# A change to a kernel

A Trainium2 kernel in Tile for eight cores. Each change is traced through the code before it is run; then its result is given, and at the end why.

## The inputs

From the reference program:

~~~python
D_MODEL = 1024
BATCH = 1
SEQ = 1024
DEPTH = 1
D_MIX = D_MODEL
D_PLE = 256
DA = D_MIX // 2
HA = 4
DA_V = DA // HA
DA_QK = DA_V // 2
DB = D_MIX - DA
HB = 16
DB_H = DB // HB
D_IN = 3 * DA + 3 * DB
GRID_W = 64
WIN_R = 8
WIN_C = 16
Q_COLS = 16
K_COLS = 32
ROPE_THETA = 10000.0
EPS = 1e-6
Q_BLOCK = 128
NEG = -1e30
N_GROUPS = 4
EXPERTS_PER_GROUP = 8
N_EXPERTS = N_GROUPS * EXPERTS_PER_GROUP
TOP_K = 2
D_EXPERT = 512
MOE_BLOCK = 128
kernel_name = 'hybrid_diffattn_natten_hmoe_encoder'
_drawn_inputs = setup_float32
def setup_float32(seed: int = 0) -> dict:
    key = jax.random.key(0)
    ks = jax.random.split(key, 25)
    f = jnp.float32
    def nrm(k, shape, scale):
        return jax.random.normal(k, shape, f) * scale
    return {
        'x': nrm(ks[0], (BATCH, SEQ, D_MODEL), 1.0),
        'p': nrm(ks[1], (DEPTH, BATCH, SEQ, D_PLE), 1.0),
        'g_mix': 1.0 + nrm(ks[2], (DEPTH, D_MODEL), 0.02),
        'w_in': nrm(ks[3], (DEPTH, D_MODEL, D_IN), D_MODEL ** -0.5),
        'g_qa': 1.0 + nrm(ks[4], (DEPTH, DA_QK), 0.02),
        'g_ka': 1.0 + nrm(ks[5], (DEPTH, DA_QK), 0.02),
        'lam_q1': nrm(ks[6], (DEPTH, DA_QK), 0.1),
        'lam_k1': nrm(ks[7], (DEPTH, DA_QK), 0.1),
        'lam_q2': nrm(ks[8], (DEPTH, DA_QK), 0.1),
        'lam_k2': nrm(ks[9], (DEPTH, DA_QK), 0.1),
        'g_sub': 1.0 + nrm(ks[10], (DEPTH, DA_V), 0.02),
        'g_qb': 1.0 + nrm(ks[11], (DEPTH, DB_H), 0.02),
        'g_kb': 1.0 + nrm(ks[12], (DEPTH, DB_H), 0.02),
        'rpb': nrm(ks[13], (DEPTH, HB, 2 * WIN_R - 1, 2 * WIN_C - 1), 0.1),
        'w_out': nrm(ks[14], (DEPTH, D_MIX, D_MODEL), D_MIX ** -0.5),
        'g_ffn': 1.0 + nrm(ks[15], (DEPTH, D_MODEL), 0.02),
        'w_rg': nrm(ks[16], (DEPTH, D_MODEL, N_GROUPS), D_MODEL ** -0.5),
        'w_re': nrm(ks[17], (DEPTH, D_MODEL, N_EXPERTS), D_MODEL ** -0.5),
        'w1': nrm(ks[18], (DEPTH, N_EXPERTS, D_MODEL, D_EXPERT), D_MODEL ** -0.5),
        'w3': nrm(ks[19], (DEPTH, N_EXPERTS, D_MODEL, D_EXPERT), D_MODEL ** -0.5),
        'w2': nrm(ks[20], (DEPTH, N_EXPERTS, D_EXPERT, D_MODEL), D_EXPERT ** -0.5),
        'g_plg': 1.0 + nrm(ks[21], (DEPTH, D_MODEL), 0.02),
        'w_plg': nrm(ks[22], (DEPTH, D_MODEL, D_MODEL), D_MODEL ** -0.5),
        'w_ple': nrm(ks[23], (DEPTH, D_PLE, D_MODEL), D_PLE ** -0.5),
        'g_ple': 1.0 + nrm(ks[24], (DEPTH, D_MODEL), 0.02),
    }
def setup_float32(seed=0):
    import zlib
    import numpy as np
    out = dict(_drawn_inputs(seed))
    spreads = {}
    factors = {'g_qa': 2.833,
     'g_ka': 2.73,
     'lam_q1': 2.759,
     'lam_k2': 6.179,
     'g_sub': 3.119,
     'g_qb': 8.0,
     'g_kb': 8.0,
     'rpb': 3.666,
     'g_ffn': 2.73,
     'g_plg': 26.718,
     'g_ple': 25.192}
    for name, (base, spread) in spreads.items():
        noise = np.random.default_rng([zlib.crc32(name.encode()), seed]).standard_normal(out[name].shape)
        drawn = base * np.exp(spread * noise) if base else spread * noise
        out[name] = __import__('jax').numpy.asarray(drawn.astype(out[name].dtype))
    for name, factor in factors.items():
        out[name] = (out[name] * factor).astype(out[name].dtype)
    return out
def setup_inputs():
    return {k: jnp.asarray(v).astype(jnp.bfloat16) for k, v in setup_float32(0).items()}
~~~

## The kernel

This version passes the check below. Parts that the changes do not touch are left out, as marked.

~~~python
import numpy as np
import concourse.bass as bass
import concourse.tile as tile
from concourse import mybir
from concourse.libnrt import PhysicalAddress, get_dma_mask_from_physical, logical_to_physical_core_id
from concourse.kernels.custom_comms import mesh
from concourse.kernels.custom_comms.operand import DstId, remote_transfer
F32, F16, BF16 = mybir.dt.float32, mybir.dt.float16, mybir.dt.bfloat16
U32, I32 = mybir.dt.uint32, mybir.dt.int32
ACT = mybir.ActivationFunctionType
ALU = mybir.AluOpType
AX = mybir.AxisListType
GROUP = [list(range(8))]
EPS = 1e-6
NEG = -1e30
CAP = 96
MORE = (1024 - 1) // CAP
LAM_INIT = 0.2
def input_shard_spec():
    ax = ("core_a", "core_b", "hbm")
    return {
        "w1": (None, ax, None, None),
        "w3": (None, ax, None, None),
        "w2": (None, ax, None, None),
    }
def consts():
    inv = 10000.0 ** (-np.arange(0, 64, 2, dtype=np.float32) / np.float32(64))
    ang = np.arange(1024, dtype=np.float32)[:, None] * inv[None, :].astype(np.float32)
    cos, sin = np.cos(ang), np.sin(ang)
    rope = np.concatenate([cos, cos, -sin, sin], axis=1).astype(np.float32)
    rope = rope.reshape(8, 128, 128).transpose(1, 0, 2).copy()
    e = np.zeros((32, 64, 64), np.float32)
    kc = np.arange(64)[:, None]
    qc = np.arange(64)[None, :]
    cs = np.clip(qc - 8, 0, 48)
    valid = (kc >= cs) & (kc < cs + 16)
# ... lines 37 to 42 left out
    tri = np.triu(np.ones((128, 128), np.float32))
    return rope, e2, ident, tri
NEAR = (0, 1, 2, 4)
def send_to_first(tc, tcc, parts):
    for arm in tc.SwitchCoreId([mybir.EngineType.Pool]):
        me = arm.logical % 8
        pd = logical_to_physical_core_id(arm.logical - me, arm.node_id_4, trn_type="TRN2")
        free = get_dma_mask_from_physical(arm.pa.phys, pd)
        mask = sum(1 << e for e in [e for e in range(16) if free >> e & 1][:8])
        pa = PhysicalAddress.from_phys(pd)
        for near, far, src, dst in parts:
            tcc.remote_dma_fused([remote_transfer(
                dst_ids=[DstId(rid=pa.rid, pnc=pa.pnc)], dma_engine_mask=mask,
                remote_sem=(near if me in NEAR else far).sem, src=src, dst=dst(me))])
def kernel(tc, ins, outs):
# ... lines 58 to 68 left out
    with tc.sbuf_pool(name="keep", bufs=1) as keep, contextlib.ExitStack() as stack, \
            tc.psum_pool(name="psA", bufs=3) as psA, tc.psum_pool(name="psB", bufs=2) as psB:
        def bankA(dt=F32):
            return psA.tile([128, 1024 if dt == F32 else 2048], dt, name="A")
        def bankB(dt=F32):
            return psB.tile([128, 512 if dt == F32 else 1024], dt, name="B")
        def warm(n, lhsT, rhs):
            t = bankB()
            for _ in range(n):
                nc.tensor.matmul(t[:], lhsT=lhsT, rhs=rhs, start=True, stop=True)
# ... lines 79 to 81 left out
        zt = mid.tile([128, 3, 512], BF16, name="zt")
        sendD = mid.tile([128, 8, 128], F32, name="sendD")
        sendN = mid.tile([128, 8, 64], F32, name="sendN")
        recvD = mid.tile([128, 8, 128], F32, name="recvD")
        recvN = mid.tile([128, 8, 64], F32, name="recvN")
        id16 = keep.tile([128, 128], F16, name="id16")
        idb = keep.tile([128, 128], BF16, name="idb")
        id32 = keep.tile([128, 128], F32, name="id32")
        epsc = keep.tile([128, 1], F32, name="epsc")
        nc.vector.memset(epsc[:], EPS)
        nc.vector.memset(zt[:], 0.0)
        nc.gpsimd.dma_start(out=idb[:], in_=idb_d[:, :])
        nc.gpsimd.dma_start(out=id16[:], in_=id16_d[:, :])
        nc.scalar.preload_act_table_set("natural_log_exp_and_others")
        wout = mid.tile([128, 8, 1024], BF16, name="wout")
        W1 = [keep.tile([128, 8, 512], BF16, name=f"W1_{e}") for e in range(4)]
        W3 = []
        pleh = keep.tile([128, 1024], F32, name="pleh")
        xown = mid.tile([128, 1024], BF16, name="xown")
        gfT = keep.tile([128, 8], F32, name="gfT")
        gplT = keep.tile([128, 8], F32, name="gplT")
        pleh16 = keep.tile([128, 1024], F16, name="pleh16")
        gsub = keep.tile([128, 128], F32, name="gsub")
        iota32 = keep.tile([128, 32], F32, name="iota32")
        iotaX = keep.tile([128, 8, CAP], F16, name="iotaX")
        mhalf = keep.tile([128, 1], F32, name="mhalf")
        tokid = keep.tile([128, 8], F32, name="tokid")
        capi = keep.tile([128, MORE], F32, name="capi")
        trash = keep.tile([128, 1], F32, name="trash")
        tri = keep.tile([128, 256], F16, name="tri")
        lamt = keep.tile([128, 8], F32, name="lamt")
        xf_all = nc.dram_tensor("xf_all", [1024, 1024], F16)
        acc = [nc.dram_tensor(f"acc{j}", [1152, 512], BF16) for j in range(2)]
        gple = mid.tile([128, 1024], BF16, name="gple")
        pown = mid.tile([128, 256], BF16, name="pown")
        wple = mid.tile([128, 2, 1024], BF16, name="wple")
        gs = mid.tile([128, 128], BF16, name="gs")
        gplb = mid.tile([128, 8], BF16, name="gplb")
        wrb = mid.tile([128, 8, 40], BF16, name="wrb")
        woown = mid.tile([128, 1024], BF16, name="woown", tag="oA")
        gfb = mid.tile([128, 8], BF16, name="gfb")
        Wh = mid.tile([128, 2, 8, 40], F16, name="Wh")
        xl = mid.tile([128, 40], F32, name="xl")
        lv = mid.tile([128, 4, 64], BF16, name="lv")
        lpr = mid.tile([128, 2, 64], F32, name="lpr")
        def loads():
# ... lines 128 to 142 left out
            for e in range(4):
                nc.sync.dma_start(out=W1[e][:], in_=ins["w1"][0, e].rearrange("(k p) f -> p k f", p=128))
            for j in range(2):
                for r in range(0, 9, 3):
                    nc.sync.dma_start(out=acc[j][r * 128:r * 128 + 384, :].rearrange("(r p) f -> p r f", p=128), in_=zt[:])
        def embedding():
            nc.gpsimd.tensor_scalar(out=gsub[:], in0=gs[:], scalar1=1.0 - LAM_INIT, scalar2=None, op0=ALU.mult)
            nc.gpsimd.iota(iota32[:], pattern=[[1, 32]], base=0, channel_multiplier=0, allow_small_or_imprecise_dtypes=True)
            nc.gpsimd.memset(mhalf[:], -0.5)
# ... lines 152 to 160 left out
            nc.vector.tensor_tensor(out=lamt[:, 4:5], in0=lamt[:, 3:4], in1=lamt[:, 2:3], op=ALU.subtract)
            nc.vector.tensor_scalar(out=lamt[:, 5:6], in0=lamt[:, 4:5], scalar1=-LAM_INIT, scalar2=None, op0=ALU.add)
            pT = mid.tile([128, 2, 128], BF16, name="pT")
            ps = bankB(BF16)
            for k in range(2):
                nc.tensor.transpose(ps[:, k * 128:k * 128 + 128], pown[:, k * 128:k * 128 + 128], idb[:])
            nc.vector.tensor_copy(out=pT[:].rearrange("p k c -> p (k c)"), in_=ps[:, 0:256])
            pp = bankA()
# ... lines 169 to 174 left out
            nc.scalar.activation(out=lamt[:, 7:8], in_=lamt[:, 6:7], func=ACT.Exp, scale=-0.5)
            nc.vector.tensor_scalar(out=lamt[:, 7:8], in0=lamt[:, 7:8], scalar1=0.5, scalar2=None, op0=ALU.mult)
            nc.vector.scalar_tensor_tensor(out=pleh[:], in0=pp[:], scalar=lamt[:, 7:8], in1=gple[:], op0=ALU.mult, op1=ALU.mult)
            nc.gpsimd.tensor_copy(out=pleh16[:], in_=pleh[:])
        def router_prep():
            xoT = mid.tile([128, 8, 128], BF16, name="xoT", tag="osq")
            sc32 = mid.tile([128, 1024], F32, name="sc32", tag="ohl")
            sc16 = mid.tile([128, 2048], F16, name="sc16", tag="oT")
            wr = sc32[:, 0:320].rearrange("p (k c) -> p k c", k=8)
            WOR = sc32[:, 320:640].rearrange("p (k c) -> p k c", k=8)
# ... lines 185 to 191 left out
            for src, dst in [(woown, wor), (xown, xl[:])]:
                tp = bankB(BF16)
                for k in range(8):
                    nc.tensor.transpose(tp[:, k * 128:k * 128 + 128], src[:, k * 128:k * 128 + 128], idb[:])
                nc.scalar.copy(out=xoT[:].rearrange("p k c -> p (k c)"), in_=tp[:])
                lp = bankB()
# ... lines 198 to 206 left out
        with tc.sbuf_pool(name="att", bufs=1, side="right") as att:
            T1 = att.tile([128, 2, 1024], F16, name="T1")
            T2 = att.tile([65, 2, 1024], F16, name="T2")
            TN = att.tile([97, 4, 1024], F16, name="TN")
            VD = att.tile([128, 8, 258], F16, name="VD")
            VN = att.tile([128, 8, 2, 34], F16, name="VN")
            TQ = att.tile([128, 2, 12, 2, 64], BF16, name="TQ")
            mneg = att.tile([128, 3, 8], F16, name="mneg")
            mf = att.tile([128, 2, 8], F32, name="mf")
            lo = [0, 0, 0, 1, 2, 3, 4, 4]
            hi = [3, 3, 4, 5, 6, 7, 7, 7]
            def tq_block(i, kt):
                return (kt - i) + (9 if 2 <= i <= 5 else 3)
            pairs = []
            for kt in range(8):
# ... lines 222 to 226 left out
            ntr = att.tile([128, 640], BF16, name="ntr")
            def nat_max(h, i):
                S = bankA()
                n = (hi[i] - lo[i] + 1) * 128
                for a in range(0, n, 512):
                    z = min(n, a + 512)
                    nc.tensor.matmul(S[:, a:z], lhsT=TN[0:96, h, i * 128:i * 128 + 128],
                                     rhs=TN[0:96, 2 + h, lo[i] * 128 + a:lo[i] * 128 + z], start=True, stop=True)
                b0 = tq_block(i, lo[i])
                nc.vector.tensor_tensor_reduce(
                    out=ntr[:, 0:n], in0=S[:, 0:n],
                    in1=TQ[:, h, b0:b0 + hi[i] - lo[i] + 1].rearrange("p b a k -> p (b a k)"),
                    scale=1.0, scalar=-3.0e38, op0=ALU.add, op1=ALU.max, accum_out=mf[:, h, i:i + 1])
            def nat_mrow(h, hf):
                hs = slice(hf * 4, hf * 4 + 4)
                nc.vector.tensor_scalar(out=mneg[:, 1 + h, hs], in0=mf[:, h, hs], scalar1=-1.0, scalar2=None, op0=ALU.mult)
                mb = bankB()
                for i in range(4):
                    nc.tensor.matmul(mb[96:97, i * 128:i * 128 + 128], lhsT=mneg[:, 1 + h, hf * 4 + i:hf * 4 + i + 1],
                                     rhs=id16[:], start=True, stop=True, tile_position=(0, 96))
                nc.scalar.copy(out=TN[96:97, h, hf * 512:hf * 512 + 512], in_=mb[96:97, :])
            def nat_score(h, kt):
                a, z = pairs[kt]
                n = (z - a + 1) * 128
                S = bankA()
                for c in range(0, n, 512):
# ... lines 253 to 255 left out
                    for i in range(a + c // 128, a + e // 128):
                        nc.tensor.matmul(S[:, (i - a) * 128:(i - a + 1) * 128],
                                         lhsT=TQ[:, h, tq_block(i, kt)].rearrange("p a k -> p (a k)"),
                                         rhs=idb[:], start=False, stop=i == a + e // 128 - 1)
                nc.scalar.activation(out=PN[:, h, off[kt]:off[kt] + n], in_=S[:, 0:n], func=ACT.Exp)
            def nat_pv(i):
                O = bankB()
                Ov = O[:, 0:68].rearrange("p (h d) -> p h d", h=2)
                for h in range(2):
                    for kt in range(lo[i], hi[i] + 1):
                        c = off[kt] + (i - pairs[kt][0]) * 128
                        nc.tensor.matmul(Ov[:, h, 0:33], lhsT=PN[:, h, c:c + 128], rhs=VN[:, kt, h, 0:33],
                                         start=kt == lo[i], stop=kt == hi[i])
                rc = smw.tile([128, 2], F32, name="rcn")
                nc.vector.reciprocal(out=rc[:], in_=Ov[:, :, 32])
                nc.vector.tensor_tensor(out=sendN[:, i, :].rearrange("p (h d) -> p h d", h=2), in0=Ov[:, :, 0:32],
                                        in1=rc[:].unsqueeze(2).to_broadcast([128, 2, 32]), op=ALU.mult)
            def dif_max(i):
                S = bankA()
                for hf in range(2):
                    nc.tensor.matmul(S[:, hf * 512:hf * 512 + 512], lhsT=T1[:, 0, i * 128:i * 128 + 128],
                                     rhs=T1[:, 1, hf * 512:hf * 512 + 512], start=True, stop=True)
                nc.vector.tensor_reduce(out=mneg[:, 0, i:i + 1], in_=S[:], axis=AX.X, op=ALU.max, negate=True)
            def dif_mrow(hf):
                mb = bankB()
                for i in range(4):
                    nc.tensor.matmul(mb[64:65, i * 128:i * 128 + 128], lhsT=mneg[:, 0, hf * 4 + i:hf * 4 + i + 1],
                                     rhs=id16[:], start=True, stop=True)
                nc.vector.tensor_copy(out=T2[64:65, 0, hf * 512:hf * 512 + 512], in_=mb[64:65, :])
            def dif_score(kt):
                S = bankA()
                for hf in range(2):
                    o = S[:, hf * 512:hf * 512 + 512]
                    nc.tensor.matmul(o, lhsT=T1[:, 1, kt * 128:kt * 128 + 128], rhs=T1[:, 0, hf * 512:hf * 512 + 512],
                                     start=True, stop=False)
                    nc.tensor.matmul(o, lhsT=T2[:, 1, kt * 128:kt * 128 + 128], rhs=T2[:, 0, hf * 512:hf * 512 + 512],
                                     start=False, stop=True)
                nc.scalar.activation(out=PT[:, kt, :], in_=S[:], func=ACT.Exp)
            def dif_pv(i):
                O = bankB()
                for kt in range(8):
                    lt = PT[:, kt, i * 128:i * 128 + 128]
                    nc.tensor.matmul(O[:, 0:129], lhsT=lt, rhs=VD[:, kt, 0:129], start=kt == 0, stop=False)
                    nc.tensor.matmul(O[:, 0:128], lhsT=lt, rhs=VD[:, kt, 130:258], start=False, stop=kt == 7)
                rc = smw.tile([128, 1], F32, name="rc")
                nc.vector.reciprocal(out=rc[:], in_=O[:, 128:129])
                nc.scalar.activation(out=sendD[:, i, :], in_=O[:, 0:128], func=ACT.Copy, scale=rc[:])
            with tc.sbuf_pool(name="pr", bufs=1, side="right") as pr, tc.sbuf_pool(name="prw", bufs=2, side="right") as prw:
                gm = pr.tile([128, 8], BF16, name="gm")
                gm32 = pr.tile([128, 8], F32, name="gm32")
                wraw = pr.tile([128, 8, 448], BF16, name="wraw")
                whi = pr.tile([128, 8, 448], F16, name="whi")
                wlo = pr.tile([128, 8, 384], F16, name="wlo")
                xT = pr.tile([128, 8, 1024], BF16, name="xT")
# ... lines 310 to 321 left out
                rp = pr.tile([30, 2, 32], BF16, name="rp")
                nc.gpsimd.memset(rp[:], 1.0)
                rps = ins["rpb"][0, bass.ds(pid * 2, 2), :, :].rearrange("h r c -> (h r) c")
                gains = pr.tile([128, 2, 64], BF16, name="gains")
                for j, nm in enumerate(["g_qa", "g_ka"]):
                    nc.gpsimd.dma_start(out=gains[:, j, :], in_=ins[nm][0:1, :].partition_broadcast(128))
                gnb = pr.tile([128, 2, 32], BF16, name="gnb")
                for j, nm in enumerate(["g_qb", "g_kb"]):
                    nc.gpsimd.dma_start(out=gnb[:, j, :], in_=ins[nm][0:1, :].partition_broadcast(128))
                rope = pr.tile([128, 8, 128], F32, name="rope")
                e2 = pr.tile([64, 64, 64], BF16, name="e2")
# ... lines 333 to 342 left out
                gn = pr.tile([128, 4, 32], F32, name="gn")
                for j in range(2):
                    nc.gpsimd.tensor_scalar(out=gn[:, j, :], in0=gnb[:, 0, :], scalar1=32 ** -0.5, scalar2=None, op0=ALU.mult)
                    nc.gpsimd.tensor_copy(out=gn[:, 2 + j, :], in_=gnb[:, 1, :])
                g32 = pr.tile([128, 2, 64], F32, name="g32")
                for j, s in enumerate([0.125, 1.0]):
                    nc.gpsimd.tensor_scalar(out=g32[:, j, :], in0=gains[:, j, :], scalar1=s, scalar2=None, op0=ALU.mult)
                Ct = pr.tile([128, 8, 2, 64], F32, name="Ct")
                St = pr.tile([128, 8, 2, 64], F32, name="St")
# ... lines 352 to 358 left out
                cst6 = pr.tile([128, 6], F32, name="cst6")
                nc.vector.memset(cst6[:, 0:2], 1.0 / 64)
                nc.vector.memset(cst6[:, 2:6], 1.0 / 32)
                ones = pr.tile([128, 1], BF16, name="ones")
# ... lines 363 to 373 left out
                def project(b):
                    pp = bankA()
                    ppv = pp[:].rearrange("p (t c) -> p t c", t=2)
                    xs = pr.tile([128, 8, 256], BF16, name="xs")
# ... lines 378 to 385 left out
                    for t in range(2):
                        for k in range(8):
                            nc.tensor.matmul(ppv[:, t, 448:449], lhsT=xs[:, k, t * 128:t * 128 + 128], rhs=ones[:],
                                             start=k == 0, stop=k == 7)
                    return ppv
                def post(b, ppv):
                    sm = prw.tile([128, 64], F32, name="sm")
# ... lines 393 to 401 left out
                    sq = prw.tile([128, 2, 256], F32, name="sq")
# ... lines 403 to 411 left out
                    for t in range(2):
# ... lines 413 to 416 left out
                        nc.vector.tensor_scalar(out=VN[:, ti, :, 0:32], in0=ppv[:, t, 384:448].rearrange("p (h d) -> p h d", h=2),
                                                scalar1=rsx[:, t:t + 1], scalar2=None, op0=ALU.mult)
                    nq = prw.tile([128, 2, 2, 64], F32, name="nq")
                    nc.vector.tensor_tensor(out=nq[:], in0=ppv[:, :, 0:128].rearrange("p t (g d) -> p t g d", d=64),
                                            in1=f6[:, :, 0:2].unsqueeze(3).to_broadcast([128, 2, 2, 64]), op=ALU.mult)
                    nn = prw.tile([128, 2, 4, 32], F32, name="nn")
                    nc.vector.tensor_tensor(out=nn[:], in0=ppv[:, :, 128:256].rearrange("p t (g d) -> p t g d", d=32),
                                            in1=f6[:, :, 2:6].unsqueeze(3).to_broadcast([128, 2, 4, 32]), op=ALU.mult)
                    ra = prw.tile([128, 2, 2, 64], F32, name="ra")
                    rb = prw.tile([128, 2, 2, 64], F32, name="rb")
# ... lines 427 to 432 left out
                    st = prw.tile([128, 2, 704], F16, name="st")
# ... lines 434 to 445 left out
                    nc.gpsimd.tensor_tensor(out=kn[:, :, :, 2, :], in0=nn[:, :, 2:4, :], in1=kn[:, :, :, 0, :], op=ALU.subtract)
                    return st
                def turn(b, st):
                    tp = bankA(F16)
                    tpv = tp[:].rearrange("p (s t c) -> p s t c", s=8, t=2)
                    for t in range(2):
                        for s, (a, w) in enumerate([(0, 128), (128, 128), (0, 64), (256, 64), (320, 96), (416, 96), (512, 96), (608, 96)]):
                            nc.tensor.transpose(tpv[0:w, s, t, :], st[:, t, a:a + w], id16[:])
                    cs = slice(b * 256, b * 256 + 256)
                    tq = tp[:].rearrange("p (s c) -> p s c", s=8)
                    nc.scalar.copy(out=TN[0:96, :, cs], in_=tq[0:96, 4:8, :])
                    nc.vector.tensor_copy(out=T1[:, :, cs], in_=tq[:, 0:2, :])
                    nc.scalar.copy(out=T2[0:64, :, cs], in_=tq[0:64, 2:4, :])
                warm(18, zt[:, 0, 0:128], zt[:, 0, :])
                pps = [project(0), project(1)]
                rpT = pr.tile([64, 30], BF16, name="rpT")
                ps = bankB(BF16)
                nc.tensor.transpose(ps[0:64, 0:30], rp[:].rearrange("p a b -> p (a b)"), idb[0:30, 0:30])
                nc.vector.tensor_copy(out=rpT[:], in_=ps[0:64, 0:30])
                rpv = rpT[:].rearrange("p (h r) -> p h r", h=2)
# ... lines 466 to 499 left out
            for e in range(4):
                W3.append(late1.tile([128, 8, 512], BF16, name=f"W3_{e}"))
                nc.sync.dma_start(out=W3[e][:], in_=ins["w3"][0, e].rearrange("(k p) f -> p k f", p=128))
            W2 = [late1.tile([128, 4, 1024], BF16, name=f"W2_{e}") for e in range(1)]
            for e in range(1):
                nc.sync.dma_start(out=W2[e][:], in_=ins["w2"][0, e].rearrange("(k p) f -> p k f", p=128))
            with tc.sbuf_pool(name="sm", bufs=1, side="right", reuse_waits="tile") as smp, tc.sbuf_pool(name="smw", bufs=2, side="right", reuse_waits="tile") as smw:
                PT = smp.tile([128, 8, 1024], F16, name="PT")
                PN = smp.tile([128, 2, off[-1]], F16, name="PN")
# ... lines 509 to 514 left out
                for hf in range(2):
                    dif_mrow(hf)
                for j in range(8):
                    nat_score(1, j)
                    dif_score(j)
                for j in range(8):
                    nat_pv(j)
                mesh.tile_mesh_alltoall_device(tc, recvN[:], sendN[:], "R P S F -> S P R F", replica_groups=GROUP)
                for j in range(8):
                    dif_pv(j)
        own = stack.enter_context(tc.sbuf_pool(name="own", bufs=1, reuse_waits="tile"))
        st1 = own.tile([128, 32], F32, name="st1")
        ohl = mid.tile([128, 2, 1024], F16, name="ohl", tag="ohl")
        oT = mid.tile([128, 2, 8, 128], F16, name="oT", tag="oT")
        oA = mid.tile([128, 4, 128], F32, name="oA", tag="oA")
        osq = mid.tile([128, 4, 128], F32, name="osq", tag="osq")
        hp = [bankA()[:, 0:512] for _ in range(2)]
        lp = bankB()
        def o_half(n):
            f = slice(n * 512, n * 512 + 512)
            if n:
                hi_, lo_ = [ohl[:, l, f].rearrange("p (h d) -> p h d", h=8) for l in range(2)]
                nc.scalar.copy(out=hi_, in_=recvN[:])
                nc.vector.tensor_tensor(out=lo_, in0=recvN[:], in1=hi_, op=ALU.subtract)
            else:
                hi_, lo_ = [ohl[:, l, f].rearrange("p (h d) -> p h d", h=4) for l in range(2)]
                nc.vector.tensor_tensor(out=hi_, in0=oA[:], in1=st1[:, 8:12].unsqueeze(2).to_broadcast([128, 4, 128]), op=ALU.mult)
                for h_ in range(4):
                    nc.vector.scalar_tensor_tensor(out=lo_[:, h_], in0=oA[:, h_], scalar=st1[:, 8 + h_:9 + h_], in1=hi_[:, h_],
                                                   op0=ALU.mult, op1=ALU.subtract)
            tp = bankB(F16)
            tpv = tp[:].rearrange("p (l k c) -> p l k c", l=2, k=4)
            ks = range(n * 4, n * 4 + 4)
            for l in range(2):
                for k in range(4):
                    nc.tensor.transpose(tpv[:, l, k, :], ohl[:, l, n * 512 + k * 128:n * 512 + k * 128 + 128], id16[:])
                (nc.vector.tensor_copy if l else nc.scalar.copy)(out=oT[:, l, n * 4:n * 4 + 4], in_=tpv[:, l])
                for j in range(2 - l):
                    for k in ks:
                        nc.tensor.matmul(lp[:, 0:40], lhsT=oT[:, l, k, :], rhs=Wh[:, j, k, :], start=n == 1 and l == 0 and j == 0 and k == 4,
                                         stop=n == 0 and l == 1 and k == 3)
            for hf in range(2):
                if n:
                    nc.tensor.matmul(hp[hf], lhsT=idb[:], rhs=xown[:, hf * 512:hf * 512 + 512], start=True, stop=False)
                for k in ks:
                    nc.tensor.matmul(hp[hf], lhsT=oT[:, 0, k, :],
                                     rhs=wout[:, k, hf * 512:hf * 512 + 512], start=False, stop=n == 0 and k == 3)
        o_half(1)
        mesh.tile_mesh_alltoall_device(tc, recvD[:], sendD[:], "R P S F -> S P R F", replica_groups=GROUP, stream="d")
        rv = recvD[:].rearrange("p (h m) f -> p h m f", m=2)
        nc.vector.scalar_tensor_tensor(out=oA[:], in0=rv[:, :, 1, 0:128], scalar=nlam, in1=rv[:, :, 0, 0:128],
                                       op0=ALU.mult, op1=ALU.add)
        nc.scalar.activation(out=osq[:], in_=oA[:], func=ACT.Square)
        nc.vector.tensor_reduce(out=st1[:, 0:4], in_=osq[:], axis=AX.X, op=ALU.add)
        nc.scalar.activation(out=st1[:, 4:8], in_=st1[:, 0:4], func=ACT.Ln, scale=1.0 / 128, bias=epsc[:])
        nc.scalar.activation(out=st1[:, 8:12], in_=st1[:, 4:8], func=ACT.Exp, scale=-0.5)
        nc.gpsimd.tensor_tensor(out=oA[:], in0=oA[:], in1=gsub[:].unsqueeze(1).to_broadcast([128, 4, 128]), op=ALU.mult)
        for e in range(1, 4):
            W2.append(own.tile([128, 4, 1024], BF16, name=f"W2_{e}"))
        wplg = own.tile([128, 8, 1024], BF16, name="wplg")
        for e in (1, 2):
            nc.gpsimd.tensor_copy(out=W2[e][:, 0, 0:1], in_=recvD[:, 0, 0:1])
            nc.sync.dma_start(out=W2[e][:], in_=ins["w2"][0, e].rearrange("(k p) f -> p k f", p=128))
        o_half(0)
        L = own.tile([128, 40], F32, name="L")
        g8 = own.tile([128, 8], F32, name="g8")
        gi = own.tile([128, 8], U32, name="gi")
        gif = own.tile([128, 16], F32, name="gif")
        oh4 = own.tile([128, 4], F32, name="oh4")
        e8 = own.tile([128, 8], F32, name="e8")
        ei = own.tile([128, 8], U32, name="ei")
        d5 = own.tile([128, 8], F32, name="d5")
        G1 = own.tile([128, 32], F32, name="G1")
        G2 = own.tile([128, 32], F32, name="G2")
        scr = own.tile([128, 1024], F32, name="scr")
        nc.vector.tensor_tensor(out=L[:], in0=lp[:, 0:40], in1=xl[:], op=ALU.add)
        nc.vector.max(out=g8[:], in_=L[:, 0:8])
        nc.vector.max_index(out=gi[:], in_max=g8[:], in_values=L[:, 0:8])
        nc.vector.tensor_scalar(out=d5[:, 0:4], in0=L[:, 0:4], scalar1=g8[:, 0:1], scalar2=None, op0=ALU.subtract)
        nc.vector.tensor_copy(out=gif[:, 0:1], in_=gi[:, 0:1])
        nc.vector.tensor_scalar(out=oh4[:], in0=iota32[:, 0:4], scalar1=gif[:, 0:1], scalar2=-1.0e30, op0=ALU.not_equal, op1=ALU.mult)
        lg = L[:, 8:40]
        nc.vector.tensor_tensor(out=lg.rearrange("p (g e) -> p g e", g=4), in0=lg.rearrange("p (g e) -> p g e", g=4),
                                in1=oh4[:].unsqueeze(2).to_broadcast([128, 4, 8]), op=ALU.add)
        nc.vector.max(out=e8[:], in_=lg)
        nc.vector.max_index(out=ei[:], in_max=e8[:], in_values=lg)
        nc.vector.tensor_copy(out=gif[:, 4:6], in_=ei[:, 0:2])
        nc.vector.tensor_tensor(out=d5[:, 4:5], in0=e8[:, 1:2], in1=e8[:, 0:1], op=ALU.subtract)
        nc.vector.tensor_scalar(out=G1[:], in0=iota32[:], scalar1=gif[:, 4:5], scalar2=None, op0=ALU.is_equal)
        nc.vector.tensor_scalar(out=G2[:], in0=iota32[:], scalar1=gif[:, 5:6], scalar2=None, op0=ALU.is_equal)
        for hf in range(2):
            cs = slice(hf * 512, hf * 512 + 512)
            nc.scalar.activation(out=scr[:, cs], in_=hp[hf], func=ACT.Square, accum_out=st1[:, 12 + hf:13 + hf])
            if hf == 0:
                nc.vector.tensor_scalar(out=st1[:, 15:16], in0=st1[:, 12:13], scalar1=1.0 / 1024, scalar2=EPS, op0=ALU.mult, op1=ALU.add)
        nc.scalar.activation(out=st1[:, 14:15], in_=st1[:, 13:14], func=ACT.Ln, scale=1.0 / 1024, bias=st1[:, 15:16])
        rstd = st1[:, 14:15]
        nc.scalar.activation(out=rstd, in_=rstd, func=ACT.Exp, scale=-0.5)
        nc.scalar.activation(out=d5[:, 0:5], in_=d5[:, 0:5], func=ACT.Exp, scale=rstd)
        xf16 = own.tile([128, 1024], F16, name="xf16", tag="xf16")
        for hf in range(2):
            nc.scalar.activation(out=xf16[:, hf * 512:hf * 512 + 512], in_=hp[hf], func=ACT.Copy, scale=rstd)
        nc.vector.tensor_reduce(out=gif[:, 2:3], in_=d5[:, 0:4], axis=AX.X, op=ALU.add)
        nc.vector.scalar_tensor_tensor(out=gif[:, 8:9], in0=d5[:, 4:5], scalar=1.0, in1=gif[:, 2:3], op0=ALU.add, op1=ALU.mult)
        nc.vector.reciprocal(out=gif[:, 9:10], in_=gif[:, 8:9])
        nc.vector.scalar_tensor_tensor(out=G1[:], in0=G2[:], scalar=d5[:, 4:5], in1=G1[:], op0=ALU.mult, op1=ALU.add)
        nc.vector.tensor_scalar(out=G1[:], in0=G1[:], scalar1=gif[:, 9:10], scalar2=None, op0=ALU.mult)
        warm(5, idb[:], W1[3][:, 0, :])
        gp = bankB()
        nc.tensor.transpose(gp[0:32, 0:128], G1[:], id32[:])
        GT = own.tile([32, 128], F32, name="GT")
        nc.vector.tensor_copy(out=GT[:], in_=gp[0:32, 0:128])
        warm(3, idb[:], W1[3][:, 0, :])
        GR = own.tile([4, 8, 128], F32, name="GR")
        with tc.collective(replica_groups=GROUP, shared_outs=[GR[:], xf_all[:, :]], sems=2, stream="x") as cx:
            cx.remote_dma_broadcast_einops(GR[:], GT[:], remote_sem=cx.sems[0], rearrange="R (S e) t -> S e R t")
            cx.remote_dma_broadcast_einops(xf_all[:, :], xf16[:], remote_sem=cx.sems[1], repeat="R p f -> S (R p) f")
            cx.wait_inc(cx.sems[0], 16, acquire=[GR[:]])
            cx.wait_inc(cx.sems[1], 16, acquire=[xf_all[:, :]])
        h = own.tile([128, 1024], F32, name="h")
        for hf in range(2):
            nc.scalar.copy(out=h[:, hf * 512:hf * 512 + 512], in_=hp[hf])
        midc.__exit__(None, None, None)
        Gs = own.tile([128, 8, 4], F32, name="Gs")
        gp = bankB()
        for t in range(8):
            nc.tensor.transpose(gp[:, t * 4:t * 4 + 4], GR[:, t, :], id32[0:4, 0:4])
        M = own.tile([128, 8, 4], F16, name="M")
        nc.vector.tensor_scalar(out=M[:].rearrange("p t e -> p (t e)"), in0=gp[:, 0:32], scalar1=0.0, scalar2=None, op0=ALU.is_gt)
        nc.vector.tensor_copy(out=Gs[:].rearrange("p t e -> p (t e)"), in_=gp[:, 0:32])
        cp = bankB()
        cpv = cp[:, 0:32].rearrange("p (t e) -> p t e", e=4)
        nc.tensor.matmul(cpv, lhsT=tri[:, 0:128], rhs=M[:], start=True, stop=False)
        for t in range(7):
            nc.tensor.matmul(cpv[:, t + 1:8], lhsT=tri[:, 128:256], rhs=M[:, t, :].unsqueeze(1).to_broadcast([128, 7 - t, 4]),
                             start=False, stop=t == 6)
        for t in range(8):
            nc.tensor.matmul(cp[:, 32:36], lhsT=tri[:, 128:256], rhs=M[:, t, :], start=t == 0, stop=t == 7)
        slot = own.tile([128, 8, 4], F32, name="slot")
        slot16 = own.tile([128, 4, 8], F16, name="slot16")
        nc.vector.tensor_tensor(out=slot[:], in0=cpv, in1=M[:], op=ALU.mult)
        nc.vector.tensor_scalar(out=slot16[:].rearrange("p e t -> p t e"), in0=slot[:], scalar1=-1.0, scalar2=None, op0=ALU.add)
        TW = own.tile([128, 8, 4, 4], F16, name="TW")
        nc.gpsimd.memset(TW[:], 1.0)
        nc.gpsimd.tensor_copy(out=TW[:, :, :, 0], in_=tokid[:].unsqueeze(2).to_broadcast([128, 8, 4]))
        nc.gpsimd.tensor_copy(out=TW[:, :, :, 1], in_=Gs[:])
        cmax = own.tile([128, 1], F32, name="cmax")
        cmaxi = own.tile([128, 1], I32, name="cmaxi")
        fin = stack.enter_context(tc.sbuf_pool(name="fin", bufs=1, side="right", reuse_waits="tile"))
        recvY = [fin.tile([128, 8, 256], BF16, name=f"recvY{j}") for j in range(4)]
        og = [fin.tile([128, 8, 512], BF16, name=f"og{j}") for j in range(2)]
        last = contextlib.ExitStack()
        tcc = last.enter_context(tc.collective(replica_groups=GROUP, shared_outs=[t[:] for t in recvY + og], sems=8, stream="y"))
        with tc.sbuf_pool(name="ex", bufs=1, side="right") as ex, tc.sbuf_pool(name="exw", bufs=2, side="right") as exw, \
                tc.sbuf_pool(name="exy", bufs=4, side="right") as exy:
            def tables(j):
                return (ex.tile([128, 4, 4], F32, name=f"info{j}"), ex.tile([128, 4], U32, name=f"idg{j}"),
                        ex.tile([128, 4], U32, name=f"ids{j}"), ex.tile([128, 4], F32, name=f"inv{j}"))
            def dispatch(e, slots, tabs, XG):
                info, idg, ids, inv = tabs
                OH = exy.tile([128, 8, CAP], F16, name="OH")
                nc.vector.tensor_tensor(out=OH[:], in0=iotaX[:], in1=slots[:, e, :].unsqueeze(2).to_broadcast([128, 8, CAP]),
                                        op=ALU.is_equal)
                ip = bankB()
                for t in range(8):
                    nc.tensor.matmul(ip[0:CAP, 0:4], lhsT=OH[:, t, :], rhs=TW[:, t, e, :], start=t == 0, stop=t == 7)
                nc.vector.tensor_copy(out=idg[0:CAP, e:e + 1], in_=ip[0:CAP, 0:1])
                nc.gpsimd.indirect_dma_start(out=XG[:], out_offset=None, in_=xf_all[:, :],
                                             in_offset=bass.IndirectOffsetOnAxis(ap=idg[0:CAP, e:e + 1], axis=0))
                nc.vector.tensor_copy(out=info[0:CAP, e, :], in_=ip[0:CAP, 0:4])
                nc.vector.tensor_scalar(out=inv[0:CAP, e:e + 1], in0=info[0:CAP, e, 2:3], scalar1=-1.0, scalar2=1.0, op0=ALU.mult, op1=ALU.add)
                nc.vector.scalar_tensor_tensor(out=ids[0:CAP, e:e + 1], in0=inv[0:CAP, e:e + 1], scalar=trash[0:CAP],
                                               in1=info[0:CAP, e, 0:1], op0=ALU.mult, op1=ALU.add)
            def flip(XG):
                tp = bankA(F16)
                for k in range(8):
                    nc.tensor.transpose(tp[:, k * 128:k * 128 + CAP], XG[:, k * 128:k * 128 + 128], id16[0:CAP, 0:CAP])
                XT = exw.tile([128, 8, CAP], F16, name="XT")
                for k in range(0, 8, 4):
                    nc.vector.tensor_tensor(out=XT[:, k:k + 4], in0=tp[:, k * 128:k * 128 + 512].rearrange("p (k c) -> p k c", k=4)[:, :, 0:CAP],
                                            in1=gfT[:, k:k + 4].unsqueeze(2).to_broadcast([128, 4, CAP]), op=ALU.mult)
                return XT
            def hidden(e, XT, between=lambda: None):
                hT = exw.tile([128, 4 * CAP], F16, name="hT")
                hs = exw.tile([128, 4 * CAP], F32, name="hs")
                h13 = bankA()
                for j, W in enumerate([W1, W3]):
                    for f in range(4):
                        for k in range(8):
                            nc.tensor.matmul(h13[:, j * 512 + f * CAP:j * 512 + f * CAP + CAP],
                                             lhsT=W[e][:, k, f * 128:f * 128 + 128], rhs=XT[:, k, :], start=k == 0, stop=k == 7)
                    if j == 0:
                        nc.scalar.activation(out=hs[:], in_=h13[:, 0:4 * CAP], func=ACT.Silu)
                        between()
                nc.vector.tensor_tensor(out=hT[:], in0=hs[:], in1=h13[:, 512:512 + 4 * CAP], op=ALU.mult)
                return hT
            def output(e, hT, tabs):
                info, _, ids, _ = tabs
                for hf in range(2):
                    yp = bankB()
                    for f in range(4):
                        nc.tensor.matmul(yp[0:CAP], lhsT=hT[:, f * CAP:f * CAP + CAP], rhs=W2[e][:, f, hf * 512:hf * 512 + 512],
                                         start=f == 0, stop=f == 3)
                    ys = exy.tile([CAP, 512], BF16, name="ys")
                    nc.scalar.activation(out=ys[:], in_=yp[0:CAP], func=ACT.Copy, scale=info[0:CAP, e, 1:2])
                    nc.gpsimd.indirect_dma_start(out=acc[hf][:, :], out_offset=bass.IndirectOffsetOnAxis(ap=ids[0:CAP, e:e + 1], axis=0),
                                                 in_=ys[:], in_offset=None, compute_op=ALU.add)
            tabs = tables(0)
            XG = [ex.tile([CAP, 1024], F16, name=f"XG{e}") for e in range(4)]
            over = ex.tile([128, MORE], F32, name="over")
            with tc.high_priority():
                nc.vector.tensor_reduce(out=cmax[:], in_=cp[:, 32:36], axis=AX.X, op=ALU.max)
                nc.vector.tensor_scalar(out=over[:], in0=capi[:], scalar1=cmax[:], scalar2=None, op0=ALU.is_lt)
                nc.vector.tensor_reduce(out=cmax[:], in_=over[:], axis=AX.X, op=ALU.add)
                nc.vector.tensor_copy(out=cmaxi[:], in_=cmax[:])
            tc.mark_branch_hint_location("more", 0)
            dispatch(0, slot16, tabs, XG[0])
            slotO = ex.tile([128, 4, 8], F16, name="slotO")
            nc.vector.tensor_copy(out=slotO[:], in_=slot16[:])
            tabsO = tables(1)
            XO = ex.tile([CAP, 1024], F16, name="XO")
            more = nc.values_load(cmaxi[0:1, 0:1], min_val=0, max_val=MORE)
            with tc.If(more > 0, preferred_fallthrough_block=True, label="more"):
                with tc.For_i(0, more, 1):
                    nc.vector.tensor_scalar(out=slotO[:], in0=slotO[:], scalar1=-float(CAP), scalar2=None, op0=ALU.add)
                    for e in range(4):
                        dispatch(e, slotO, tabsO, XO)
                        output(e, hidden(e, flip(XO)), tabsO)
            with tc.manual_schedule(engines={mybir.EngineType.PE}):
                XT, hT = [flip(XG[0])], []
                dispatch(1, slot16, tabs, XG[1])
                def meanwhile(e):
                    if e:
                        output(e - 1, hT[e - 1], tabs)
                    else:
                        for n in (2, 3):
                            dispatch(n, slot16, tabs, XG[n])
                        for dst, src in [(W2[3][:], ins["w2"][0, 3]), (wplg[:], ins["w_plg"][0])]:
                            nc.gpsimd.tensor_copy(out=dst[0:CAP, 0, 0:1], in_=XG[3][:, 0:1])
                            nc.sync.dma_start(out=dst, in_=src.rearrange("(k p) f -> p k f", p=128))
                    if e < 3:
                        XT.append(flip(XG[e + 1]))
                for e in range(4):
                    hT.append(hidden(e, XT[e], lambda: meanwhile(e)))
                output(3, hT[3], tabs)
        quart = [slice(q * 256, q * 256 + 256) for q in range(4)]
        half = [slice(0, 512), slice(512, 1024)]
        for q in range(4):
            cs = slice(q % 2 * 256, q % 2 * 256 + 256)
            tcc.remote_dma_broadcast_einops(recvY[q][:], acc[q // 2][0:1024, cs], remote_sem=tcc.sems[q],
                                            rearrange="R (S p) f -> S p R f")
        hg = own.tile([128, 1024], F16, name="hg", tag="xf16")
        hgT = own.tile([128, 8, 128], F16, name="hgT", tag="xfT")
        h2 = own.tile([128, 1024], F32, name="h2", tag="xf")
        zp = bankA()
        sp = bankA()
        def total(q):
            tcc.wait_inc(tcc.sems[q], 16, acquire=[recvY[q][:]])
            for r in range(8):
                nc.tensor.matmul(sp[:, quart[q]], lhsT=idb[:], rhs=recvY[q][:, r, :], start=r == 0, stop=r == 7)
            nc.vector.tensor_tensor(out=hg[:, quart[q]], in0=h[:, quart[q]], in1=sp[:, quart[q]], op=ALU.add)
            nc.scalar.activation(out=scr[:, quart[q]], in_=hg[:, quart[q]], func=ACT.Square, accum_out=st1[:, 16 + q:17 + q])
            if q < 3:
                nc.vector.tensor_scalar(out=st1[:, 20 + q:21 + q], in0=st1[:, 16 + q:17 + q], scalar1=4.0 / 1024,
                                        scalar2=st1[:, 19 + q:20 + q] if q else 4 * EPS, op0=ALU.mult, op1=ALU.add)
        def turned(q):
            tp = bankB(F16)
            for k in range(2):
                nc.tensor.transpose(tp[:, k * 128:k * 128 + 128], hg[:, q * 256 + k * 128:q * 256 + k * 128 + 128], id16[:])
            nc.vector.tensor_tensor(out=hgT[:, q * 2:q * 2 + 2], in0=tp[:, 0:256].rearrange("p (k c) -> p k c", k=2),
                                    in1=gplT[:, q * 2:q * 2 + 2].unsqueeze(2).to_broadcast([128, 2, 128]), op=ALU.mult)
        def gate(q, zf):
            for k in range(q * 2, q * 2 + 2):
                nc.tensor.matmul(zp[:, half[zf]], lhsT=hgT[:, k, :], rhs=wplg[:, k, half[zf]], start=k == 0, stop=k == 7)
        def embedded(q):
            nc.gpsimd.tensor_tensor(out=h2[:, quart[q]], in0=hg[:, quart[q]], in1=pleh[:, quart[q]], op=ALU.add)
        warm(16, idb[:], W1[3][:, 0, :])
        for q in range(4):
            total(q)
            if q:
                gate(q - 1, 0)
            turned(q)
            if q:
                gate(q - 1, 1)
                embedded(q - 1)
        gate(3, 0)
        gate(3, 1)
        nc.vector.tensor_scalar(out=st1[:, 23:24], in0=st1[:, 19:20], scalar1=4.0 / 1024, scalar2=st1[:, 22:23], op0=ALU.mult, op1=ALU.add)
        nc.gpsimd.tensor_tensor(out=st1[:, 24:25], in0=st1[:, 23:24], in1=mhalf[:], op=ALU.pow)
        embedded(3)
        ob = own.tile([128, 1024], BF16, name="ob")
        for hf in range(2):
            cs = half[hf]
            nc.scalar.activation(out=hg[:, cs], in_=zp[:, cs], func=ACT.Tanh, scale=st1[:, 24:25])
            nc.vector.tensor_tensor(out=hg[:, cs], in0=hg[:, cs], in1=pleh16[:, cs], op=ALU.mult)
            nc.vector.tensor_tensor(out=ob[:, cs], in0=hg[:, cs], in1=h2[:, cs], op=ALU.add)
        sems = tcc.sems
        send_to_first(tc, tcc, [(sems[4], sems[5], ob[:, half[0]], lambda me: og[0][:, me, :]),
                                (sems[6], sems[7], ob[:, half[1]], lambda me: og[1][:, me, :])])
        with tc.If(pid == 0):
            for hf in range(2):
                for near in range(2):
                    ranks = NEAR if near == 0 else [r for r in range(8) if r not in NEAR]
                    tcc.wait_inc(sems[4 + 2 * hf + near], 32, acquire=[og[hf][:, r, :] for r in ranks])
                    for j, r in enumerate(ranks):
                        src = og[hf][:, r, :] if r else ob[:, half[hf]]
                        (nc.sync if j % 2 else nc.scalar).dma_start(out=out[0, r * 128:r * 128 + 128, half[hf]], in_=src)
        last.close()
~~~

## The check

Each version is built for the chip and then run in the instruction-level simulator with its race detector on. The run must end, and the outputs must be finite and agree with the reference within bounds. A version can fail by a data race, a semaphore race, a deadlock, NaN or inf, wrong values, a read of memory that it has not written, or a refusal by the build. The simulator fills memory that was never written with NaN and refuses most reads of bytes that still belong to an earlier tile. Tile gives a tile its slot at its first write; tiles of one tag take their slots in the order in which the code first writes them, while other ready work may be reordered; a deadlock over slots is found when the kernel is built.

## Change 1, to the kernel above

~~~diff
--- before.py
+++ after.py
@@ -670,11 +670,13 @@
             def tables(j):
                 return (ex.tile([128, 4, 4], F32, name=f"info{j}"), ex.tile([128, 4], U32, name=f"idg{j}"),
                         ex.tile([128, 4], U32, name=f"ids{j}"), ex.tile([128, 4], F32, name=f"inv{j}"))
-            def dispatch(e, slots, tabs, XG):
-                info, idg, ids, inv = tabs
-                OH = exy.tile([128, 8, CAP], F16, name="OH")
+            def onehot(e, slots, pool=exw, name="OH"):
+                OH = pool.tile([128, 8, CAP], F16, name=name)
                 nc.vector.tensor_tensor(out=OH[:], in0=iotaX[:], in1=slots[:, e, :].unsqueeze(2).to_broadcast([128, 8, CAP]),
                                         op=ALU.is_equal)
+                return OH
+            def dispatch(e, OH, tabs, XG):
+                info, idg, ids, inv = tabs
                 ip = bankB()
                 for t in range(8):
                     nc.tensor.matmul(ip[0:CAP, 0:4], lhsT=OH[:, t, :], rhs=TW[:, t, e, :], start=t == 0, stop=t == 7)
@@ -728,7 +730,8 @@
                 nc.vector.tensor_reduce(out=cmax[:], in_=over[:], axis=AX.X, op=ALU.add)
                 nc.vector.tensor_copy(out=cmaxi[:], in_=cmax[:])
             tc.mark_branch_hint_location("more", 0)
-            dispatch(0, slot16, tabs, XG[0])
+            dispatch(0, onehot(0, slot16), tabs, XG[0])
+            ohs = [None] + [onehot(e, slot16, ex, f"OH{e}") for e in range(1, 3)]
             slotO = ex.tile([128, 4, 8], F16, name="slotO")
             nc.vector.tensor_copy(out=slotO[:], in_=slot16[:])
             tabsO = tables(1)
@@ -738,17 +741,18 @@
                 with tc.For_i(0, more, 1):
                     nc.vector.tensor_scalar(out=slotO[:], in0=slotO[:], scalar1=-float(CAP), scalar2=None, op0=ALU.add)
                     for e in range(4):
-                        dispatch(e, slotO, tabsO, XO)
+                        dispatch(e, onehot(e, slotO), tabsO, XO)
                         output(e, hidden(e, flip(XO)), tabsO)
             with tc.manual_schedule(engines={mybir.EngineType.PE}):
+                for e in range(1, 3):
+                    dispatch(e, ohs[e], tabs, XG[e])
+                warm(4, idb[:], W1[3][:, 0, :])
                 XT, hT = [flip(XG[0])], []
-                dispatch(1, slot16, tabs, XG[1])
                 def meanwhile(e):
                     if e:
                         output(e - 1, hT[e - 1], tabs)
                     else:
-                        for n in (2, 3):
-                            dispatch(n, slot16, tabs, XG[n])
+                        dispatch(3, onehot(3, slot16), tabs, XG[3])
                         for dst, src in [(W2[3][:], ins["w2"][0, 3]), (wplg[:], ins["w_plg"][0])]:
                             nc.gpsimd.tensor_copy(out=dst[0:CAP, 0, 0:1], in_=XG[3][:, 0:1])
                             nc.sync.dma_start(out=dst, in_=src.rearrange("(k p) f -> p k f", p=128))
~~~

### Trace

1. Hunks, in order.
 - Hunk 1 splits `dispatch`. A new `onehot(e, slots, pool=exw, name="OH")` allocates and writes the `[128, 8, CAP]` F16 tile; `dispatch` now takes the finished `OH`. The tag "OH" moves from `exy` (bufs=4) to `exw` (bufs=2).
 - Hunk 2 calls `dispatch(0, onehot(0, slot16), ...)` and builds `ohs`, two tiles "OH1" and "OH2" in `ex` (bufs=1), on VectorE before the `If`.
 - Hunk 3a passes `onehot(e, slotO)` inside the `For_i`.
 - Hunk 3b, in the manually ordered PE section, puts `dispatch(1)`, `dispatch(2)` and `warm(4, ...)` ahead of `flip(XG[0])`, and drops the `dispatch(1)` that followed it.
 - Hunk 3c reduces the loop over n = 2, 3 in `meanwhile(0)` to `dispatch(3, onehot(3, slot16), ...)`. PSUM tag "B" gets one more tile.

2. Python names. `pool=exw` is evaluated at the `def`, which lies inside the `with` that binds `exw`. `ohs` is `[None, OH1, OH2]`, so `ohs[e]` for e = 1, 2 hits the right entries. Callers of `dispatch`: e = 0 before the branch, 0..3 in the loop, 1 and 2 in the PE block, 3 in `meanwhile`. All pass a tile as second argument; none still passes `slot16`. Each e from 0 to 3 is dispatched exactly once on the ordinary path.

3. Do "OH1" and "OH2" share one slot of `ex`? The variable inside `onehot` is always `OH`, but the name passed differs. `XG = [ex.tile([CAP, 1024], F16, name=f"XG{e}") for e in range(4)]` also relies on names giving separate slots in a pool with bufs=1. OH1 and OH2 are therefore distinct slots.

4. Space. One OH tile is 8 * 96 * 2 = 1536 bytes per partition. `exy` loses 4 * 1536 = 6144. `exw` gains 2 * 1536 = 3072, and `ex` gains 2 * 1536 = 3072. The net change is 0 bytes, and 1536 is a multiple of 32, so padding adds nothing. Space closes exactly.

5. Rotation of "OH" in `exw` with two slots. First writes in code order: the tile for e = 0, then four in the loop body, then the tile for e = 3. Each is read only by the eight matmuls `lhsT=OH[:, t, :]` of its own `dispatch`. In the loop, e = 0 and e = 1 take two slots; e = 2 waits for the matmuls of e = 0. Those matmuls need `TW` and a bank of "B", neither of which depends on the OH of e = 2. Four uses per trip over two slots come out even, as do `XT`, `hT` and `hs` in this same pool and same loop. The e = 3 tile comes last, when the e = 0 matmuls, which precede the branch, have nothing pending against them. No cycle over slots arises.

6. Can OH1 or OH2 be read before being written, or with changed source data? They are written from `slot16`, which is written by `nc.vector.tensor_scalar(out=slot16[:]...` before. The loop decrements only `slotO`, a separate tile copied from `slot16`. So OH1 and OH2 hold first-round slots whichever way the branch goes. Tile orders the matmul behind the VectorE write.

7. PSUM tag "B", two slots, in PE order of the section: ip1, ip2, the warm tile, then ip3 in `meanwhile(0)`, then the `yp` tiles. The question is whether the PE can wait on something that itself needs later PE work.
 - ip1 and ip2 need slots of earlier tiles such as `cp` and the ip of e = 0. Their readers are VectorE copies (`slot`, `cmax`, `idg`, `info`), already fed by issued PE work.
 - The warm tile needs ip1's slot. ip1's PSUM readers are `idg[0:CAP, 1:2]` and `info[0:CAP, 1, :]`; both need only ip1. The later `inv` and `ids` operations read SBUF.
 - ip3 needs ip2's slot, freed by the same two kinds of copy. The warm tile has no reader and ends when its four matmuls end.
 So the waits run strictly backwards in PE order.

8. Is the warm call legal? `t[:]` is `[128, 512]` F32, one bank; `lhsT=idb[:]` is `[128, 128]` BF16, and `W1[3][:, 0, :]` is `[128, 512]` BF16. Both live in `keep`. W1 is loaded in `loads`, and the earlier line `warm(5, idb[:], W1[3][:, 0, :])` already reads exactly these operands. The four matmuls each have start=True and overwrite the same columns, and no accumulation group is open in that bank, since each B tile owns its bank and ip1 and ip2 end their groups with stop=t == 7.

9. Tag "A", three slots of two banks. `flip(XG[0])` takes one and frees it after its two VectorE reads. In `hidden(0)` `h13` holds one, and `meanwhile(0)` takes one for `flip(XG[1])`. That is at most three including a lingering earlier flip, unchanged by the diff. `XT` has two slots: XT0 is needed by the W3 matmuls after `between()`, XT1 takes the other. For e = 1, XT2 needs XT0's slot, whose readers ended with `hidden(0)`. No block there.

10. Gather order and VectorE. `dispatch(1)` and `dispatch(2)` now issue their gathers to `XG[1]` and `XG[2]` before `flip(XG[0])`. These are separate tiles from `XG[0]`, and `idg` columns 1 and 2 are separate too. Does the PE wait for XG[0] while its gather waits for something behind it? XG[0]'s gather reads `idg[0:CAP, 0:1]`, from the e = 0 matmuls before the branch. On VectorE, the copies of ip1 and ip2 and the e = 3 comparison depend on nothing the PE issues after `flip(XG[0])`. The `tp` reads of the flip follow PE transposes which wait on that gather.

11. `meanwhile(0)` once `dispatch(3)` alone remains: `nc.gpsimd.tensor_copy(out=dst[0:CAP, 0, 0:1], in_=XG[3][:, 0:1])` still comes after the gather into `XG[3]`, so W2[3] and wplg are delayed as before. The e = 3 comparison is new only in pool: its `slots[:, 3, :]` broadcast and `iotaX` are SBUF operands at partition 0, legal for VectorE.

12. Later consumers. `output(e, ...)` reads `info[0:CAP, e, 1:2]` and `ids[0:CAP, e:e + 1]`; entries 1 and 2 are written earlier now, 3 in `meanwhile(0)` well before `output(3)`. The scatter-adds into `acc` keep their order e = 0..3, one `output` each. Does the loop's `tabsO` overlap? `tables(1)` yields names with suffix 1, distinct from `tables(0)`: info1 against info0; "OH1" collides with none of them.

13. Weighing. The arithmetic is the same set of comparisons, matmuls, gathers and adds, with only placement and PE order changed; bytes in the right-hand pools sum to the same total. The riskiest new access is the warm tile between ip2 and ip3 in a two-slot PSUM tag under fixed PE order. It closes because ip1's readers, `nc.vector.tensor_copy(out=idg[0:CAP, e:e + 1], in_=ip[0:CAP, 0:1])` and the `info` copy, need nothing issued later on the PE. The second risk is the "OH" rotation through the loop with two slots, closed in step 5. The forecast is that the version passes.

Verdict before the run: it passes the check (chance of passing: 90 in 100).

### Result

The version passed the check.

## Why change 1 passed

A near version deadlocked:

~~~text
concourse.bass_interp.DeadlockException: Deadlock detected!
Tile OH_1906 (needed by I-1892, BassTileConditionalBlock from kernel.py::740) is waiting for a slot of tag 'OH' (without tag= or offset=, a tile's tag is its name) of pool 'exy' (bufs=4); only 2 of that tag's slots are held (by OH_1867, OH_1869), but this control-flow block can't start until as many are free as its body uses.
If the tiles on a line above must be live at the same time, raise bufs= for their tag or give some of them another tag.
Core 0, ins I-2385, InstMatmult from kernel.py::682 deadlocked waiting for instruction I-2373, InstMatmult from kernel.py::718 to start in instruction I-2385
[cut]
~~~

From that version to this one:

~~~diff
--- before.py
+++ after.py
@@ -671,6 +671,6 @@
                 return (ex.tile([128, 4, 4], F32, name=f"info{j}"), ex.tile([128, 4], U32, name=f"idg{j}"),
                         ex.tile([128, 4], U32, name=f"ids{j}"), ex.tile([128, 4], F32, name=f"inv{j}"))
-            def onehot(e, slots):
-                OH = exy.tile([128, 8, CAP], F16, name="OH")
+            def onehot(e, slots, pool=exw, name="OH"):
+                OH = pool.tile([128, 8, CAP], F16, name=name)
                 nc.vector.tensor_tensor(out=OH[:], in0=iotaX[:], in1=slots[:, e, :].unsqueeze(2).to_broadcast([128, 8, CAP]),
                                         op=ALU.is_equal)
@@ -732,5 +732,5 @@
             tc.mark_branch_hint_location("more", 0)
             dispatch(0, onehot(0, slot16), tabs, XG[0])
-            ohs = [None] + [onehot(e, slot16) for e in range(1, 3)]
+            ohs = [None] + [onehot(e, slot16, ex, f"OH{e}") for e in range(1, 3)]
             slotO = ex.tile([128, 4, 8], F16, name="slotO")
             nc.vector.tensor_copy(out=slotO[:], in_=slot16[:])
~~~

The place where this could most easily have broken is the pair of one-hot tiles written before `tc.If(more > 0, ...)` and read only after it, by `dispatch(e, ohs[e], tabs, XG[e])` in the PE section. They stay live across the whole conditional block. The line that keeps this right is `ohs = [None] + [onehot(e, slot16, ex, f"OH{e}") for e in range(1, 3)]`: each gets a tag of its own in `ex`, so it takes nothing from tag "OH".

The near version wrote them with `onehot(e, slot16)` into "OH" of `exy` (bufs=4). Its message says two of the four slots were held, by OH_1867 and OH_1869, and that the block "can't start until as many are free as its body uses". These are likely the tiles for e = 1 and e = 2. The body creates four "OH" tiles, which use all four slots of that tag, so two free slots did not suffice, and the holders' readers come after the block.

In this version the body's tiles rotate over two slots of `exw`. The only earlier holder is the e = 0 tile, whose eight matmuls stand before the block, so both slots come free. The rule about a block's slots comes from the message.

On a chip. No chip run of this version is shown, and a pass in the simulator leaves that open.

The trace in hindsight. The forecast was right. Steps 3 and 5 together decided it: step 3 gives OH1 and OH2 separate slots, and step 5 shows the e = 0 tile's readers precede the branch. Step 5 treated the loop as ordinary rotation and never stated that the conditional block needs its slots free before it starts; nor did any step name tiles of a block's tag held across it as the danger. Its reasons therefore close that risk only in part. Step 13 is wrong that the matmuls are the same set, since `warm(4, idb[:], W1[3][:, 0, :])` adds four whose result nothing reads. Step 7 calls the operations that write `slot` and `cmax` copies, though they are a multiply and a reduction. Neither slip touches the forecast. Step 4's sums recount: 1536 bytes per tile, 6144 removed, 3072 and 3072 added. Step 8 rested partly on the left-out `loads`, though the W1 load itself is printed. The result settles the doubts over tags "A" and "B" in steps 7 and 9 for the build and simulator.

To carry over. When a change writes a tile before a Tile conditional block and its readers cannot run until after the block, check whether the block's body uses the same pool tag: the slots the tile holds must leave as many free as the body needs; if they do not, one cure is to give the tile a tag that the body does not use, as here.
